# A change to a kernel

A Trainium2 kernel in Tile. Each change is traced through the code before it is run; then its result is given, and at the end why.

## The inputs

From the reference program:

~~~python
D_MODEL = 1024
BATCH = 1
SEQ = 512
DEPTH = 1
D_MIX = D_MODEL
D_CONF = D_MIX // 4
D_ATT = D_MIX // 4
D_SC = D_MIX // 4
D_POOL = D_MIX - D_CONF - D_ATT - D_SC
HEAD_DIM = 64
N_ATT_HEADS = D_ATT // HEAD_DIM
CONF_KERNEL = 31
SC_KERNEL = 3
POOL_WINDOWS = (2, 4, 8, 16)
N_POOL_GROUPS = len(POOL_WINDOWS)
POOL_GROUP_DIM = D_POOL // N_POOL_GROUPS
D_FF = 4 * D_MODEL
D_PLE = 256
Q_BLOCK = 128
EPS = 1e-6
SPLITS = (2 * D_CONF, D_ATT, D_ATT, D_ATT, N_ATT_HEADS, D_SC, D_SC, D_SC, D_POOL)
D_IN = sum(SPLITS)
SPLIT_IDX = tuple(int(s) for s in np.cumsum(SPLITS)[:-1])
HQ_A = 8
HKV_A = 2
DH_A = 64
WINDOW = 128
BLOCK_A = 128
H_B = 4
DK_B = 128
DV_B = 256
GK_RANK = 16
GATE_NORMALIZER = 16.0
CHUNK_B = 64
SUB_B = 16
D_FF_2 = 2816
CONV_W = 3
QA_W = HQ_A * DH_A
KVA_W = HKV_A * DH_A
QKB_W = H_B * DK_B
VB_W = H_B * DV_B
SPLITS_2 = (QA_W, KVA_W, KVA_W, QKB_W, QKB_W, VB_W, VB_W, GK_RANK, D_MODEL, D_MODEL)
_drawn_inputs = setup_inputs
def setup_inputs(seed=0):
    out = dict(first_inputs(seed))
    for name, value in second_inputs(seed + 1).items():
        if name != "x":
            out[name + "_2"] = value
    return out
def setup_inputs(seed=0):
    import zlib
    import numpy as np
    out = dict(_drawn_inputs(seed))
    spreads = {}
    factors = {'b_forget': 8.0,
     'conf_ln_g': 3.285,
     'conf_ln_b': 8.0,
     'pool_scale': 2.877,
     'g_ple_pre': 5.432,
     'ln_mix_g_2': 3.074,
     'q_norm_g_2': 8.0,
     'k_norm_g_2': 8.0,
     'sinks_2': 200.0,
     'b_gk_2': 7.726,
     'gla_norm_g_2': 7.176,
     'ln_ffn_g_2': 2.71,
     'conv_b_2': 8.0}
    for name, (base, spread) in spreads.items():
        noise = np.random.default_rng([zlib.crc32(name.encode()), seed]).standard_normal(out[name].shape)
        drawn = base * np.exp(spread * noise) if base else spread * noise
        out[name] = jnp.asarray(drawn.astype(out[name].dtype))
    for name, factor in factors.items():
        out[name] = (out[name] * factor).astype(out[name].dtype)
    return out
~~~

## The kernel

This version passes the check below. Parts that the changes do not touch are left out, as marked.

~~~python
import itertools
from contextlib import ExitStack
import numpy as np
import concourse.bacc as bacc
import concourse.bass as bass
import concourse.tile as tile
from concourse import mybir
from concourse.bass_utils import run_bass_kernel_spmd
F32 = mybir.dt.float32
F32R = mybir.dt.float32r
BF16 = mybir.dt.bfloat16
U8 = mybir.dt.uint8
I32 = mybir.dt.int32
AF = mybir.ActivationFunctionType
ALU = mybir.AluOpType
AX = mybir.AxisListType
P = 128
S = 512
D = 1024
KT = D // P
NB = S // P
EPS = 1e-6
NEG = -1.0e30
CONF_KERNEL = 31
POOL_WINDOWS = (2, 4, 8, 16)
D_FF = 4096
HT = D_FF // P
D_FF_2 = 2816
HT2 = D_FF_2 // P
HCUT = (0, 11, 22, 32)
LEVELS = (64, 32, 16, 8, 4, 2, 1)
Z1 = dict(conf_a=0, conf_b=256, q=512, k=768, v=1024, f=1280, sc_h=1284, sc_b=1540, sc_c=1796, pool=2052)
Z2 = dict(qa=0, ka=512, va=640, qb=768, kb=1280, vb=1792, rb=2816, gk=3840, ga=3856, gb=4880)
_PRM = [
# ... lines 35 to 40 left out
PRM = {}
# ... lines 42 to 45 left out
NPRM = _o
def _range(c, n=P):
    return tuple(range(c, c + n))
def weight_plan():
    plan = []
    def chunk(name, blocks, pool=False):
        plan.append((name, blocks, pool))
    def kouter(name, tiles, ks, per=2, pool=0):
        for n, i in enumerate(range(0, len(ks), per)):
            chunk(name, [(k, c) for k in ks[i : i + per] for c in tiles], pool and n % pool == pool - 1)
    def mtile(name, c, ks, per=8, pool=False):
        for i in range(0, len(ks), per):
            chunk(name, [(k, c) for k in ks[i : i + per]], pool)
# ... lines 59 to 75 left out
    def ple(i):
        chunk("p", [(k, _range(0, S)) for k in range(2)])
        chunk("w_ple_proj", [(k, _range(m * P)) for m in range(4 * i, 4 * i + 4) for k in range(2)])
# ... lines 79 to 93 left out
    def head(h):
        if h:
            chunk("w_in_2", [(k, _range(z["vb"] + 256 * h, 256)) for k in range(4)])
            chunk("w_in_2", [(k, _range(z["vb"] + 256 * h, 256)) for k in range(4, 8)])
        mtile("w_in_2", _range(z["qb"] + h * P), k8)
        mtile("w_in_2", _range(z["kb"] + h * P), k8)
    def gate(h):
        for m in (2 * h, 2 * h + 1):
            mtile("w_in_2", _range(z["rb"] + m * P), k8)
# ... lines 103 to 130 left out
PLAN = weight_plan()
CHUNK_COLS = [sum(len(c) for _, c in blocks) for _, blocks, _ in PLAN]
NWT = sum(CHUNK_COLS) * P
WMAX = max(CHUNK_COLS)
RAW_BUFS = 3
SPL_BUFS = 3
LOAD_AHEAD = 4
SPLIT_AHEAD = 2
class SumSq:
    def __init__(self, bd):
        self.bd, self.parts = bd, []
        self.a = None
    def add(self, src, scale=1.0, last=False, eng=None):
        bd = self.bd
        if self.a is None:
            self.a = bd.sp.tile([P, S], F32, tag="acc", name=bd.name("acc"), bufs=2)
            self.parts.append(self.a)
            bd.nc.scalar.activation(self.a, src, AF.Square, scale=scale)
            return
        q = bd.sp.tile([P, S], F32, tag="sq", name=bd.name("sq"), bufs=2)
        bd.nc.scalar.activation(q, src, AF.Square, scale=scale)
        if last:
            self.parts.append(q)
        else:
            (eng or bd.nc.vector).tensor_tensor(self.a, self.a, q, ALU.add)
class Builder:
    def __init__(self, tc, A, ctx):
        self.tc, self.nc, self.A, self.ctx = tc, tc.nc, A, ctx
        self.n = 0
        self.const = ctx.enter_context(tc.tile_pool(name="const", bufs=1))
        self.wp = ctx.enter_context(tc.tile_pool(name="wp", bufs=1))
        self.sp = ctx.enter_context(tc.tile_pool(name="sp", bufs=1))
        self.raws, self.spl = [], []
        self.wpos = 0
        self.clock, self.tasks = 0.0, []
    def name(self, s):
        self.n += 1
        return f"{s}_{self.n}"
    def load_consts(self):
        nc, A, c = self.nc, self.A, self.const
        def ld(n, shape, dt=F32):
            t = c.tile(shape, dt, name=n)
            nc.scalar.dma_start(t, A[n])
            return t
        warm = c.tile([P, 1], F32, name="warm0")
# ... lines 176 to 180 left out
        self.ones = c.tile([P, P], F32, name="ones")
        nc.vector.memset(self.ones, 1.0)
        self.eps = c.tile([P, 1], F32, name="eps")
        nc.vector.memset(self.eps, EPS)
    def load_more_consts(self):
        nc, A, c = self.nc, self.A, self.const
        def ld(n, shape, dt=F32):
            t = c.tile(shape, dt, name=n)
            nc.sync.dma_start(t, A[n])
            return t
        tmp = self.wp.tile([P, WMAX], F32, tag="raw", name="masks", bufs=RAW_BUFS)
        nc.sync.dma_start(tmp[:, :960], A["masks"])
        self.identb = c.tile([P, P], BF16, name="identb")
        nc.vector.tensor_copy(self.identb, self.ident)
        self.cmask = c.tile([P, P], BF16, name="cmask")
        nc.vector.tensor_copy(self.cmask, tmp[:, 0:128])
        self.smask = c.tile([P, 256], BF16, name="smask")
        nc.vector.tensor_copy(self.smask, tmp[:, 128:384])
        self.lmask = c.tile([P, 7 * 256 + 512], U8, name="lmask")
        for i, (o, w) in enumerate([(384 + 64 * i, 64) for i in range(7)] + [(832, 128)]):
            nc.vector.tensor_copy(
                self.lmask[:, i * 256 : i * 256 + NB * w].rearrange("p (c k) -> p c k", c=NB),
# ... lines 203 to 205 left out
        self.hconf = c.tile([P, 2 * CONF_KERNEL], F32, name="hconf")
        nc.vector.tensor_scalar(self.hconf, self.p("conf_dw"), 0.5, None, ALU.mult)
        self.hlg = c.tile([P, 2], F32, name="hlg")
        nc.vector.tensor_scalar(self.hlg, self.p("conf_ln_g"), 0.5, None, ALU.mult)
        self.hlb = c.tile([P, 2], F32, name="hlb")
        nc.vector.tensor_scalar(self.hlb, self.p("conf_ln_b"), 0.5, None, ALU.mult)
        self.hple = c.tile([P, 8], F32, name="hple")
        nc.vector.tensor_scalar(self.hple, self.p("g_ple_post"), 0.5, None, ALU.mult)
        self.gqk = c.tile([P, 1], F32, name="gqk")
        nc.vector.tensor_tensor(self.gqk, self.p("gq"), self.p("gk"), ALU.mult)
    def p(self, n, i=None, w=1):
        o, tot = PRM[n]
        if i is None:
            return self.prm[:, o : o + tot]
        return self.prm[:, o + i : o + i + w]
    def _dma(self, i):
        cols = CHUNK_COLS[i]
        off = sum(CHUNK_COLS[:i]) * P
        raw = self.wp.tile([P, WMAX], F32, tag="raw", name=f"raw{i}", bufs=RAW_BUFS)
        self.nc.sync.dma_start(
            raw[:, :cols], self.A["wst"][off : off + cols * P].rearrange("(p c) -> p c", p=P)
        )
        self.raws.append(raw)
    def _split(self, i):
        nc = self.nc
        cols = CHUNK_COLS[i]
        hi = self.wp.tile([P, WMAX], F32R, tag="whi", name=f"whi{i}", bufs=SPL_BUFS)
        lo = self.wp.tile([P, WMAX], F32R, tag="wlo", name=f"wlo{i}", bufs=SPL_BUFS)
        raw = self.raws[i]
        with self.tc.high_priority():
            nc.scalar.activation(hi[:, :cols], raw[:, :cols], AF.Copy)
            eng = nc.gpsimd if PLAN[i][2] else nc.vector
            eng.tensor_tensor(lo[:, :cols], raw[:, :cols], hi[:, :cols].bitcast(F32), ALU.subtract)
        self.spl.append((hi, lo))
    def prefetch(self):
        while len(self.raws) < min(len(PLAN), self.wpos + LOAD_AHEAD):
            self._dma(len(self.raws))
        while len(self.spl) < min(len(PLAN), self.wpos + SPLIT_AHEAD):
            self._split(len(self.spl))
    def nextw(self, ahead=True):
        i = self.wpos
        self.wpos += 1
        if ahead:
            self.prefetch()
        while len(self.raws) <= i:
            self._dma(len(self.raws))
        while len(self.spl) <= i:
            self._split(len(self.spl))
        hi, lo = self.spl[i]
        out, c = [], 0
        for _, cols in PLAN[i][1]:
            out.append((hi[:, c : c + len(cols)], lo[:, c : c + len(cols)]))
            c += len(cols)
        return out
    def spawn(self, delay, gen):
        task = [self.clock + delay, gen]
        self.tasks.append(task)
        return task
    def tick(self, us):
        self.clock += us
        for task in list(self.tasks):
            if task[0] <= self.clock:
                self._step(task)
    def _step(self, task):
        d = next(task[1], None)
        if d is None:
            self.tasks.remove(task)
        else:
            task[0] = self.clock + d
    def finish(self, task):
        while task in self.tasks:
            self._step(task)
    def mm3(self, ps, w, x, first, last, **kw):
        mm = self.nc.tensor.matmul
        (wh, wl), (xh, xl) = w, x
        mm(ps, wl, xh, start=first, stop=False, **kw)
        mm(ps, wh, xh, start=False, stop=False, **kw)
        mm(ps, wh, xl, start=False, stop=last, **kw)
    def mm3_tok(self, ps, x, w, first, last):
        mm = self.nc.tensor.matmul
        (wh, wl), (xh, xl) = w, x
        mm(ps, xh, wl, start=first, stop=False)
        mm(ps, xh, wh, start=False, stop=False)
        mm(ps, xl, wh, start=False, stop=last)
    def mm(self, *a, **k):
        self.nc.tensor.matmul(*a, **k)
    def kouter(self, nm, xs, ks=range(8), per=2):
        pss = [self.mmps() for _ in range(nm)]
        ks = list(ks)
        mm = self.nc.tensor.matmul
        for i in range(0, len(ks), per):
            w = self.nextw()
            for a, k in enumerate(ks[i : i + per]):
                first, last = i + a == 0, i + a == len(ks) - 1
                xh, xl = xs[k]
                for m in range(nm):
                    wh, wl = w[a * nm + m]
                    mm(pss[m], wl, xh, start=first, stop=False)
                    mm(pss[m], wh, xh, start=False, stop=False)
                self.tick(nm * 0.43)
                for m in range(nm):
                    wh, wl = w[a * nm + m]
                    mm(pss[m], wh, xl, start=False, stop=last)
                self.tick(nm * 0.215)
        return pss
    def mtile(self, xs, ks=range(8), per=8):
        ps = self.mmps()
        ks = list(ks)
        for i in range(0, len(ks), per):
            w = self.nextw()
            for a, k in enumerate(ks[i : i + per]):
                self.mm3(ps, w[a], xs[k], i + a == 0, i + a == len(ks) - 1)
                self.tick(0.645)
        return ps
    def split(self, src, hi, lo, scale=None):
        nc = self.nc
        h32 = hi.bitcast(F32)
        if scale is None:
            nc.scalar.activation(hi, src, AF.Copy)
            nc.vector.tensor_tensor(lo, src, h32, ALU.subtract)
        else:
            nc.scalar.activation(hi, src, AF.Copy if isinstance(scale, float) else AF.Identity, scale=scale)
            nc.vector.scalar_tensor_tensor(lo, src, scale, h32, ALU.mult, ALU.subtract)
    def rsqrt(self, r, src, scale):
        V = self.nc.vector
        w = src.shape[1]
        x, t = (self.sp.tile([P, w], F32, tag=f"nr{i}{w}", name=self.name("nr"), bufs=2) for i in "xt")
        V.tensor_scalar(x, src, scale, EPS, ALU.mult, ALU.add)
        V.tensor_scalar(r.bitcast(I32), x.bitcast(I32), -0.5, float(0x5F1FFFF9), ALU.mult, ALU.add)
        for c, d in ((-0.703952253, 0.703952253 * 2.38924456), (-0.50000016, 1.50000047)):
            V.tensor_tensor(t, r, r, ALU.mult)
            V.scalar_tensor_tensor(t, t, c, x, ALU.mult, ALU.mult)
            V.scalar_tensor_tensor(r, t, d, r, ALU.add, ALU.mult)
    def rstd_tok(self, parts, scale, sel=None, n=1, tag="rc", ptag="aux", sqrt=False):
        nc = self.nc
        sel = self.ones[:, :1] if sel is None else sel
        ps = self.aux("st", ptag)
        for i, a in enumerate(parts):
            for b in range(NB):
                self.mm(
                    ps[:, b * n : (b + 1) * n], a[:, b * P : (b + 1) * P], sel, start=(i == 0 and b == 0),
                    stop=(i == len(parts) - 1), skip_group_check=True,
                )
        r = self.sp.tile([P, NB * n], F32, tag=tag, name=self.name(tag), bufs=3)
        if sqrt:
            nc.scalar.activation(r, ps[:, : NB * n], AF.Sqrt, bias=self.eps, scale=scale)
            nc.vector.reciprocal(r, r)
        else:
            self.rsqrt(r, ps[:, : NB * n], scale)
        return r
    def bcast(self, r, ptag="aux"):
        nc = self.nc
        ps = self.aux("bc", ptag)
        dg = self.sp.tile([P, S], F32, tag="dg", name=self.name("dg"), bufs=1)
        idb = self.ident.rearrange("p (o k) -> p o k", o=1).to_broadcast([P, 2, P])
        for i in range(2):
            s = slice(i * 256, i * 256 + 256)
            rb = r[:, 2 * i : 2 * i + 2].rearrange("p (b o) -> p b o", o=1).to_broadcast([P, 2, P])
            nc.vector.tensor_tensor(dg[:, s].rearrange("p (b k) -> p b k", b=2), idb, rb, ALU.mult)
            self.mm(ps[:, s], self.ones, dg[:, s], start=True, stop=True)
        return ps
    def bcast_sb(self, r, ptag="aux"):
        ps = self.bcast(r, ptag)
        R = self.sp.tile([P, S], F32, tag="rst", name=self.name("R"), bufs=2)
        self.nc.scalar.activation(R, ps, AF.Copy)
        return R
    def rchain(self, sq, scale, ptag="aux", sqrt=False):
        self.rc = self.rstd_tok(sq.parts, scale, ptag=ptag, sqrt=sqrt)
        yield 1.2 if sqrt else 2.4
        self.R = self.bcast_sb(self.rc, ptag)
    def sumsq(self):
        return SumSq(self)
    def pair(self, pool, tag, bufs):
        hi = pool.tile([P, S], F32R, tag=tag + "h", name=self.name(tag + "h"), bufs=bufs)
        lo = pool.tile([P, S], F32R, tag=tag + "l", name=self.name(tag + "l"), bufs=bufs)
        return hi, lo
    def psum_phase(self, ctx, name, **tags):
        self.banks, self.cycle = {}, itertools.cycle(["mm"])
        for tag, bufs in tags.items():
            pool = self.tc.tile_pool(name=name + tag, bufs=bufs, space=bass.MemoryType.PSUM, reuse_waits="tile")
            self.banks[tag] = ctx.enter_context(pool)
    def aux(self, what, tag="aux"):
        return self.banks[tag].tile([P, S], F32, tag=tag, name=self.name(what))
    def mmps(self):
        return self.aux("mm", next(self.cycle))
    def post_norm(self, sq, mg, gpost, gpre, spill=None, fill=None):
        nc = self.nc
        sq2 = self.sumsq()
        xs = []
        V, SC = nc.vector, nc.scalar
        E = mybir.EngineType
        with self.tc.manual_schedule(engines={E.DVE, E.Activation, E.PE}):
            fill = fill() if fill else iter(())
            ev = [next(fill, None)]
            r = self.rstd_tok(sq.parts, 1.0 / D, ptag="sw", sqrt=True)
            ev.append(next(fill, None))
            R = self.bcast(r, "sw")
            ev += fill
            for m in range(8):
                if m < len(ev) and ev[m]:
                    ev[m]()
                V.scalar_tensor_tensor(mg[m], mg[m], gpost[:, m : m + 1], R, ALU.mult, ALU.mult)
                V.tensor_tensor(self.h[m], self.h[m], mg[m], ALU.add)
                hi, lo = self.pair(self.xp, "x", 8)
                xs.append((hi, lo))
                SC.activation(hi, self.h[m], AF.Identity, scale=self.p(gpre, m))
                if m:
                    self.lo_split(m - 1, xs, gpre)
                if spill is not None:
                    nc.sync.dma_start(spill[m], self.h[m])
            self.lo_split(7, xs, gpre)
        for m in range(8):
            sq2.add(self.h[m], eng=nc.gpsimd)
        return xs, sq2
    def lo_split(self, m, xs, gpre):
        hi, lo = xs[m]
        self.nc.vector.scalar_tensor_tensor(lo, self.h[m], self.p(gpre, m), hi.bitcast(F32), ALU.mult, ALU.subtract)
    def block1_mixer(self):
        nc, A = self.nc, self.A
        V, SC = nc.vector, nc.scalar
        hip = self.tc.high_priority
        with self.tc.tile_pool(name="m1", bufs=1) as pl, ExitStack() as ctx:
            self.psum_phase(ctx, "ps1", mm=4, lg=2, pt=1, aux=1)
            def t(tag, bufs, shape=None, dt=F32):
                return pl.tile(shape or [P, S], dt, tag=tag, name=self.name(tag), bufs=bufs)
            xs = []
            sq = self.sumsq()
            for k in range(8):
                hi, lo = self.pair(self.xp, "x", 8)
                self.split(self.h[k], hi, lo, self.p("g_mix_pre", k))
                xs.append((hi, lo))
            for k in range(8):
                sq.add(self.h[k], last=(k == 7))
            rc = self.rstd_tok(sq.parts, 1.0 / D)
            R = self.bcast_sb(rc)
            mix = [None] * 8
            pb0, pa0, pb1, pa1 = self.kouter(4, xs, per=1)
            conv = []
            for i, (pb, pa) in enumerate(((pb0, pa0), (pb1, pa1))):
                th, ga = t("s", 4), t("s", 4)
                up = t("pad", 4, [P, S + 32])
                nc.gpsimd.memset(up[:, :30], 0.0)
                with hip():
                    V.tensor_tensor(th, pb, R, ALU.mult)
                    V.tensor_tensor(ga, pa, R, ALU.mult)
                SC.activation(th, th, AF.Tanh, scale=0.5)
                V.scalar_tensor_tensor(up[:, 30 : 30 + S], th, 1.0, ga, ALU.add, ALU.mult)
                conv.append(up)
            self.load_more_consts()
            wpool = t("wpool", 1, [P, 256])
            nc.sync.dma_start(wpool, A["wpool"])
            one256 = t("one256", 1, [P, P])
            V.memset(one256, 1.0 / 256.0)
# ... lines 459 to 461 left out
            for b in range(NB):
                ps = self.mmps()[:, :260]
                for k in range(8):
                    xh, xl = xs[k]
                    self.mm3_tok(ps, (xh[:, b * P : b * P + P], xl[:, b * P : b * P + P]), w[k], k == 0, k == 7)
                with hip():
                    SC.activation(vtok[:, b, :], ps[:, :256], AF.Identity, scale=rc[:, b : b + 1])
                    V.scalar_tensor_tensor(
                        lf[:, b, :], ps[:, 256:260], rc[:, b : b + 1], self.p("b_forget", 0, 4), ALU.mult, ALU.add
# ... lines 471 to 475 left out
            lfp = t("lfp", 1, [P, NB, P])
            nc.gpsimd.memset(lfp, 0.0)
            V.scalar_tensor_tensor(lfp[:, :, 0:128:32], lf, 0.0, l1, ALU.min, ALU.subtract)
            psc = self.aux("psc")
# ... lines 480 to 545 left out
            for i in range(2):
# ... lines 547 to 574 left out
                self.mm(ps, wpool[:, i * P : (i + 1) * P], d, start=True, stop=True)
                mix[6 + i] = self.pair(pl, "mix", 4)
                self.split(ps, *mix[6 + i], self.p("pool_scale", i))
            us = []
# ... lines 579 to 586 left out
            for i in range(2):
                self.mm(pm, one256, us[i], start=(i == 0), stop=(i == 1))
            sq = self.sumsq()
            for i in range(2):
                V.tensor_tensor(us[i], us[i], pm, ALU.subtract)
                sq.add(us[i], last=(i == 1))
            Rc = self.bcast(self.rstd_tok(sq.parts, 1.0 / 256, ptag="lg"), "lg")
            ys = []
            for i in range(2):
                u = us[i]
                V.tensor_tensor(u, u, Rc, ALU.mult)
                th = t("s", 4)
                SC.activation(th, u, AF.Tanh, scale=self.hlg[:, i : i + 1], bias=self.hlb[:, i : i + 1])
                V.tensor_scalar(u, u, self.p("conf_ln_g", i), self.p("conf_ln_b", i), ALU.mult, ALU.add)
                V.scalar_tensor_tensor(th, th, 1.0, u, ALU.add, ALU.mult)
# ... lines 602 to 605 left out
            for m in range(2):
                ps = self.aux("pw", "lg")
                for k in range(2):
                    self.mm3(ps, w[2 * m + k], ys[k], k == 0, k == 1)
                mix[m] = self.pair(self.xp, "x", 8)
                self.split(ps, *mix[m])
            mg = [self.mgp.tile([P, S], F32, tag="mg", name=self.name("mg"), bufs=8) for _ in range(8)]
            sq = self.sumsq()
            def evac(m, ps):
                sq.add(ps, last=(m == 7))
                SC.activation(mg[m], ps, AF.Copy)
                if m == 4:
                    w = self.sp.tile([P, 1], F32, name="warm1")
                    SC.activation(w, mg[m][:, :1], AF.Sqrt, bias=self.eps, scale=0.0)
# ... lines 620 to 625 left out
    def block1_mlp(self, sq, mg, spill):
        nc, A = self.nc, self.A
        V, SC = nc.vector, nc.scalar
        hip = self.tc.high_priority
        with self.tc.tile_pool(name="f1", bufs=1, reuse_waits="tile") as pl, ExitStack() as ctx:
            self.cycle = itertools.cycle(["mm"] * 4 + ["gl"] * 2)
            ctx.enter_context(self.tc.manual_schedule(engines={mybir.EngineType.PE}))
            def t(tag, bufs, shape=None, dt=F32):
                return pl.tile(shape or [P, S], dt, tag=tag, name=self.name(tag), bufs=bufs)
            pe = []
            def ple_proj():
                p_ = self.nextw()
                w = self.nextw(False)
                for m in range(4):
                    ps = self.mmps()
                    for k in range(2):
                        self.mm3(ps, w[2 * m + k], p_[k], k == 0, k == 1)
                    e = t("pe", 8)
                    pe.append(e)
                    yield lambda e=e, ps=ps: SC.activation(e, ps, AF.Copy)
            xs, sq = self.post_norm(sq, mg, self.p("g_mix_post"), "g_mlp_pre", fill=ple_proj)
            mg = [self.mgp.tile([P, S], F32, tag="mg", name=self.name("mg"), bufs=8) for _ in range(8)]
            def up_evac(ps):
                a = t("s", 3)
                V.scalar_tensor_tensor(a, ps, 0.0, R, ALU.max, ALU.mult)
                SC.activation(a, a, AF.Square)
                pr = self.pair(pl, "hid", HCUT[1])
                self.split(a, *pr)
                return pr
            hid = {}
            rt = self.spawn(19.0, self.rchain(sq, 1.0 / D, "sw", True))
            pss = self.kouter(4, xs)
            pss.append(self.mtile(xs))
            self.finish(rt)
            R = self.R
            sq = self.sumsq()
            for i, ps in enumerate(pss):
                hid[i] = up_evac(ps)
            for c in range(len(HCUT) - 1):
# ... lines 665 to 668 left out
                for m in range(8):
                    ps = self.mtile(hid, ks, 6)
                    if c == 0:
                        SC.activation(mg[m], ps, AF.Copy)
                    else:
                        V.tensor_tensor(mg[m], mg[m], ps, ALU.add)
                    if c == len(HCUT) - 2:
                        sq.add(mg[m], last=(m == 7))
            xs, sq = self.post_norm(sq, mg, self.p("g_mlp_post"), "g_ple_pre", fill=ple_proj)
            rt = self.spawn(19.0, self.rchain(sq, 1.0 / D, "sw", True))
            pss = self.kouter(4, xs)
            pss.append(self.mtile(xs))
            self.finish(rt)
            R = self.R
            sq = self.sumsq()
            def gate_evac(m, ps):
                a = t("s", 3)
                V.tensor_tensor(a, ps, R, ALU.mult)
                SC.activation(a, a, AF.Tanh, scale=0.5)
                V.scalar_tensor_tensor(pe[m], a, 1.0, pe[m], ALU.add, ALU.mult)
                sq.add(pe[m], 0.5, eng=nc.gpsimd)
            for m, ps in enumerate(pss):
                gate_evac(m, ps)
            gate_evac(5, self.mtile(xs))
            st, bc = self.aux("st", "sw"), self.aux("bc", "sw")
            dg = self.sp.tile([P, S], F32, tag="dg", name=self.name("dg"), bufs=1)
            r = self.sp.tile([P, NB], F32, tag="rc", name=self.name("rc"), bufs=3)
            parts = sq.parts + [self.sp.tile([P, S], F32, tag="sq", name=self.name("sq"), bufs=2) for _ in range(2)]
            idb = self.ident.rearrange("p (o k) -> p o k", o=1).to_broadcast([P, 2, P])
            def sums(i, hf):
                for b in (2 * hf, 2 * hf + 1):
                    self.mm(
                        st[:, b : b + 1], parts[i][:, b * P : (b + 1) * P], self.ones[:, :1], start=(i == 0 and b == 0),
                        stop=(i == 2), skip_group_check=True,
                    )
            def first_sums():
                sums(0, 0)
                sums(0, 1)
                yield from ()
            def chain(hf):
                s = slice(256 * hf, 256 * hf + 256)
                sums(1, hf)
                sums(2, hf)
                rb = r[:, 2 * hf : 2 * hf + 2]
                self.rsqrt(rb, st[:, 2 * hf : 2 * hf + 2], 1.0 / D)
                V.tensor_tensor(
                    dg[:, s].rearrange("p (b k) -> p b k", b=2), idb,
                    rb.rearrange("p (b o) -> p b o", o=1).to_broadcast([P, 2, P]), ALU.mult,
                )
                yield 2.2
                self.mm(bc[:, s], self.ones, dg[:, s], start=True, stop=True)
            def norm(m, s):
                V.scalar_tensor_tensor(pe[m][:, s], pe[m][:, s], self.hple[:, m : m + 1], bc[:, s], ALU.mult, ALU.mult)
                V.tensor_tensor(self.h[m][:, s], self.h[m][:, s], pe[m][:, s], ALU.add)
                hi, lo = xs2[m]
                SC.activation(hi[:, s], self.h[m][:, s], AF.Identity, scale=self.p("ln_mix_g", m))
                V.scalar_tensor_tensor(
                    lo[:, s], self.h[m][:, s], self.p("ln_mix_g", m), hi[:, s].bitcast(F32), ALU.mult, ALU.subtract
                )
            halves = (slice(0, 256), slice(256, 512))
            self.spawn(6.0, first_sums())
            w = [self.nextw(), self.nextw()]
            last = [(m, self.mmps(), t("s", 3)) for m in (6, 7)]
            xs2 = [self.pair(self.xp, "x", 8) for _ in range(8)]
            order = ctx.enter_context(ExitStack())
            order.enter_context(self.tc.manual_schedule(engines={mybir.EngineType.DVE}))
            for hf, s in enumerate(halves):
                for m, ps, a in last:
                    for k in range(8):
                        self.mm3(ps[:, s], w[m - 6][k], [x[:, s] for x in xs[k]], k == 0, k == 7)
                        self.tick(0.323)
                    if hf and m == 7:
                        self.finish(first)
                        norm(0, halves[0])
                    V.tensor_tensor(a[:, s], ps[:, s], R[:, s], ALU.mult)
                    SC.activation(a[:, s], a[:, s], AF.Tanh, scale=0.5)
                    V.scalar_tensor_tensor(pe[m][:, s], a[:, s], 1.0, pe[m][:, s], ALU.add, ALU.mult)
                    SC.activation(parts[m - 5][:, s], pe[m][:, s], AF.Square, scale=0.5)
                task = self.spawn(2.0, chain(hf))
                if hf == 0:
                    first = task
            xs = xs2
            for m in range(1, 4):
                norm(m, halves[0])
            zqp = [self.mmps() for _ in range(4)]
            w = self.nextw() + self.nextw()
            for s in halves:
                if s is halves[1]:
                    self.finish(task)
                    for m in range(4):
                        norm(m, s)
                    for m in range(4, 8):
                        norm(m, slice(0, S))
                    order.close()
                    sq = self.sumsq()
                    for m in range(8):
                        sq.add(self.h[m], eng=nc.gpsimd)
                        nc.sync.dma_start(spill[m], self.h[m])
                for k in range(4):
                    for m in range(4):
                        self.mm3(
                            zqp[m][:, s], w[4 * k + m], [x[:, s] for x in xs[k]], k == 0 and s is halves[0], False,
                            skip_group_check=True,
                        )
                    self.tick(1.29)
            for k in (4, 6):
                w = self.nextw()
                for a in range(2):
                    for m in range(4):
                        self.mm3(zqp[m], w[4 * a + m], xs[k + a], False, k + a == 7, skip_group_check=True)
            return xs, sq, zqp
    def block2_mixer(self, xs, sq, zqp, spill):
        nc, A = self.nc, self.A
        V, SC = nc.vector, nc.scalar
        hp = self.tc.high_priority
        with ExitStack() as ctx:
            pl = ctx.enter_context(self.tc.tile_pool(name="m2", bufs=1, reuse_waits="tile"))
            self.cycle = itertools.cycle(["mm"])
            gctx = ctx.enter_context(ExitStack())
            gl = gctx.enter_context(self.tc.tile_pool(name="m2g", bufs=1, reuse_waits="tile"))
            def t(tag, dt=F32):
                return (pl if tag in "wy" else gl).tile([P, S], dt, tag=tag, name=self.name(tag), bufs=BUFS2[tag])
            def g_(tag, bufs, shape, dt=F32):
                return gl.tile(shape, dt, tag=tag, name=self.name(tag), bufs=bufs)
            def tok_group(dst, n, per):
                pss = [self.mmps()[:, :n] for _ in range(NB)]
                for i in range(0, 8, per):
                    w = self.nextw()
                    for a in range(per):
                        k = i + a
                        xh, xl = xs[k]
                        for b in range(NB):
                            s = slice(b * P, (b + 1) * P)
                            self.mm3_tok(pss[b], (xh[:, s], xl[:, s]), w[a], k == 0, k == 7)
                with hp():
                    for b in range(NB):
                        SC.activation(dst[:, b, :], pss[b], AF.Identity, scale=rc[:, b : b + 1])
            zq, zk = [t("w") for _ in range(4)], t("w")
            rc = self.rstd_tok(sq.parts, 1.0 / D, ptag="gl")
            R = self.bcast_sb(rc, "gl")
            vt = g_("vt", 1, [P, NB, 400])
            tok_group(vt, 400, 2)
            pg = self.aux("pg", "gl")
            for b in range(NB):
# ... lines 813 to 816 left out
            for x in kts:
                nc.gpsimd.memset(x, 0.0)
            pr_ = self.aux("pr_", "sw")
            for j in range(4):
                with hp():
                    V.tensor_tensor(zq[j], zqp[j], R, ALU.mult)
                sq = t("w")
                SC.activation(sq, zq[j], AF.Square)
                for n in range(NB):
                    c = n * 8 + j * 2
                    self.mm(pr_[:, c : c + 2], sq[:, n * P : (n + 1) * P], self.bsel, start=True, stop=True)
            ps = self.mtile(xs)
            with hp():
                V.tensor_tensor(zk, ps, R, ALU.mult)
            sq = t("w")
            SC.activation(sq, zk, AF.Square)
            rq = self.sp.tile([P, 32], F32, tag="rq", name="rq", bufs=1)
            self.rsqrt(rq, pr_[:, :32], 1.0 / 64)
            V.tensor_scalar(rq, rq, 0.125, None, ALU.mult)
            rk = self.rstd_tok([sq], 1.0 / 64, self.bsel, 2, "rk", "sw")
            dg = self.sp.tile([P, S], F32, tag="dg", name=self.name("dg"), bufs=1)
            pk = self.aux("pk", "sw")
            for b in range(NB):
                s = slice(b * P, (b + 1) * P)
                for g in range(2):
                    V.tensor_scalar(dg[:, g * 256 : g * 256 + P], self.ident, rk[:, 2 * b + g : 2 * b + g + 1], None, ALU.mult)
                    self.mm(pk[64 * g : 64 * g + 64, s], self.ones[:, :64], dg[:, g * 256 : g * 256 + P], start=True, stop=True)
            V.scalar_tensor_tensor(zk, zk, self.gqk, pk, ALU.mult, ALU.mult)
            ya = [t("ya") for _ in range(4)]
            def head_in(h):
                if h == 0:
                    vh = [vt[:, c, 144:400] for c in range(NB)]
                else:
                    vb = g_("vb", 2, [P, NB, 256])
                    tok_group(vb, 256, 4)
# ... lines 852 to 859 left out
                ps = self.aux("gk", "gl")
                self.mm(ps, self.wgk[:, h * P : (h + 1) * P], gkT, start=True, stop=True)
                l1 = t("gt")
                SC.activation(l1, ps, AF.Abs, bias=self.p("b_gk", h))
# ... lines 864 to 867 left out
                for c in range(NB):
                    s = slice(c * P, (c + 1) * P)
                    V.tensor_tensor_scan(b_[:, s], self.ones, l1[:, s], 0.0, ALU.mult, ALU.add)
                return q, k, b_, vh
            def gla_head(h, q, k, b, vh):
                at = t("at")
                nc.gpsimd.memset(at, 0.0)
                ps = self.aux("lv", "gl")
                for c in range(NB):
                    s = slice(c * P, (c + 1) * P)
                    self.mm(ps[:, s], k[:, s], q[:, s], start=True, stop=True)
                V.copy_predicated(at, self.lmask[:, 7 * 256 :], ps)
                for li, B in enumerate(LEVELS):
                    nb = S // (2 * B)
                    def halves(x):
                        v = x.rearrange("p (n two b) -> p n two b", two=2, b=B)
                        return v[:, :, 0, :], v[:, :, 1, :]
                    def packed(x):
                        return x.rearrange("p (n b) -> p n b", b=B)
                    b0, b1 = halves(b)
                    r = b0[:, :, B - 1 : B].to_broadcast([P, nb, B])
                    q1 = halves(q)[1]
                    eq = g_("eq", 2, [P, 256])
                    V.tensor_tensor(packed(eq), b1, r, ALU.subtract)
                    SC.activation(eq, eq, AF.Exp, scale=1.0 / 16)
                    V.tensor_tensor(packed(eq), q1, packed(eq), ALU.mult)
                    if B > 1:
                        ek, kt = g_("ek", 2, [P, 256]), kts[li % 2]
                        V.tensor_tensor(packed(ek), b0, r, ALU.subtract)
                        SC.activation(ek, ek, AF.Exp, scale=-1.0 / 16)
                        V.tensor_tensor(halves(kt)[0], halves(k)[0], packed(ek), ALU.mult)
                    else:
                        kt = k
                    ps = self.aux("lv", "gl")
                    for c in range(NB):
                        self.mm(ps[:, c * 64 : c * 64 + 64], kt[:, c * P : (c + 1) * P], eq[:, c * 64 : c * 64 + 64], start=True, stop=True)
                    V.copy_predicated(halves(at)[1], packed(self.lmask[:, li * 256 : li * 256 + 256]), packed(ps[:, :256]))
                qe = t("gt")
                SC.activation(qe, b, AF.Exp, scale=1.0 / 16)
# ... lines 907 to 950 left out
            def head_gate(h):
                for e in range(2):
                    ps = self.mtile(xs)
                    z_, th = t("gz"), t("y")
                    with hp():
                        V.tensor_tensor(z_, ps, R, ALU.mult)
                        SC.activation(th, z_, AF.Tanh, scale=0.5)
                    V.scalar_tensor_tensor(th, th, 1.0, z_, ALU.add, ALU.mult)
                    y.append(th)
# ... lines 960 to 1013 left out
            def sig_gate():
                ps = self.mtile(xs)
                g = t("w")
                with hp():
                    V.tensor_tensor(g, ps, R, ALU.mult)
                    SC.activation(g, g, AF.Tanh, scale=0.5)
                return g
# ... lines 1021 to 1053 left out
            mp = ctx.enter_context(self.tc.tile_pool(name="m2m", bufs=1, reuse_waits="tile"))
            hp2 = self.ctx.enter_context(self.tc.tile_pool(name="hp2", bufs=1, side="right", reuse_waits="tile"))
            for m in range(8):
                h = hp2.tile([P, S], F32, name=f"hb{m}")
# ... lines 1058 to 1075 left out
            def evac(m, ps):
                V.tensor_tensor(self.h[m], self.h[m], ps, ALU.add)
                pr = self.pair(self.xp, "x", 8)
                self.split(self.h[m], *pr, self.p("ln_ffn_g", m))
                xs2.append(pr)
                sq.add(self.h[m], last=(m == 7))
# ... lines 1082 to 1086 left out
    def block2_ffn(self, xs, sq):
        nc, A = self.nc, self.A
        V, SC = nc.vector, nc.scalar
        with self.tc.tile_pool(name="f2", bufs=1, reuse_waits="tile") as pl, ExitStack() as ctx:
            self.psum_phase(ctx, "ps4", mm=7, aux=1)
            def t(tag, bufs, shape=None, dt=F32):
                return pl.tile(shape or [P, S], dt, tag=tag, name=self.name(tag), bufs=bufs)
# ... lines 1094 to 1111 left out
            R = self.bcast_sb(self.rstd_tok(sq.parts, 1.0 / D))
# ... lines 1113 to 1127 left out
def build(tc, A):
    nc = tc.nc
    with ExitStack() as ctx:
        bd = Builder(tc, A, ctx)
        dr = ctx.enter_context(tc.tile_pool(name="dr", bufs=1, space=bass.MemoryType.DRAM))
        spill = [dr.tile([P, S], F32, name=f"spill{m}") for m in range(8)]
        bd.xp = ctx.enter_context(tc.tile_pool(name="xp", bufs=1))
        bd.load_consts()
        with tc.tile_pool(name="hp", bufs=1) as hp, tc.tile_pool(name="mgp", bufs=1) as bd.mgp:
            bd.h = []
            for k in range(8):
                h = hp.tile([P, S], F32, name=f"h{k}")
# ... lines 1140 to 1146 left out
        xs, sq = bd.block2_mixer(xs, sq, zqp, spill)
# ... lines 1148 to 1150 left out
def _layout(i):
    f = np.float32
    g = {k: np.asarray(v) for k, v in i.items()}
    W = {
# ... lines 1155 to 1162 left out
    for (name, blocks, _), cols in zip(PLAN, CHUNK_COLS):
# ... lines 1164 to 1169 left out
    def tiles(x):
        x = x.reshape(-1, x.shape[-1] // P, P)
        return x.transpose(2, 1, 0).reshape(P, -1)
    def rep(x):
        return np.repeat(x.reshape(1, -1), P, 0)
# ... lines 1175 to 1180 left out
    prm = dict(
# ... lines 1182 to 1186 left out
        ln_mix_g=tiles(g["ln_mix_g_2"]), gq=np.tile(g["q_norm_g_2"][0], 2)[:, None], gk=np.tile(g["k_norm_g_2"][0], 2)[:, None],
# ... lines 1188 to 1212 left out
def kernel(**inputs):
    arrays = _layout(inputs)
    nc = bacc.Bacc("TRN2", target_bir_lowering=False, num_devices=1)
    A = {n: nc.dram_tensor(n, a.shape, mybir.dt.from_np(a.dtype), kind="ExternalInput").ap() for n, a in arrays.items()}
    A["out"] = nc.dram_tensor("out", (8, P, S), F32, kind="ExternalOutput").ap()
    with tile.TileContext(nc, schedule_with_timeline_sim=True) as tc:
        build(tc, A)
    r = run_bass_kernel_spmd(nc, [arrays], core_ids=[0])
    return np.ascontiguousarray(r.results[0]["out"].reshape(1, D, S).transpose(0, 2, 1))
~~~

## The check

Each version is built for the chip and then run in the instruction-level simulator with its race detector on. The run must end, and the outputs must be finite and agree with the reference within bounds. A version can fail by a data race, a semaphore race, a deadlock, NaN or inf, wrong values, a read of memory that it has not written, or a refusal by the build. The simulator fills memory that was never written with NaN and refuses most reads of bytes that still belong to an earlier tile. Tile gives a tile its slot at its first write; tiles of one tag take their slots in the order in which the code first writes them, while other ready work may be reordered; a deadlock over slots is found when the kernel is built.

## Change 1, to the kernel above

~~~diff
--- before.py
+++ after.py
@@ -326,7 +326,7 @@
         else:
             nc.scalar.activation(hi, src, AF.Copy if isinstance(scale, float) else AF.Identity, scale=scale)
             nc.vector.scalar_tensor_tensor(lo, src, scale, h32, ALU.mult, ALU.subtract)
-    def rsqrt(self, r, src, scale):
+    def rsqrt(self, r, src, scale, between=lambda: None):
         V = self.nc.vector
         w = src.shape[1]
         x, t = (self.sp.tile([P, w], F32, tag=f"nr{i}{w}", name=self.name("nr"), bufs=2) for i in "xt")
@@ -334,8 +334,11 @@
         V.tensor_scalar(r.bitcast(I32), x.bitcast(I32), -0.5, float(0x5F1FFFF9), ALU.mult, ALU.add)
         for c, d in ((-0.703952253, 0.703952253 * 2.38924456), (-0.50000016, 1.50000047)):
             V.tensor_tensor(t, r, r, ALU.mult)
+            between()
             V.scalar_tensor_tensor(t, t, c, x, ALU.mult, ALU.mult)
+            between()
             V.scalar_tensor_tensor(r, t, d, r, ALU.add, ALU.mult)
+            between()
     def rstd_tok(self, parts, scale, sel=None, n=1, tag="rc", ptag="aux", sqrt=False):
         nc = self.nc
         sel = self.ones[:, :1] if sel is None else sel
@@ -710,73 +713,101 @@
                 sums(1, hf)
                 sums(2, hf)
                 rb = r[:, 2 * hf : 2 * hf + 2]
-                self.rsqrt(rb, st[:, 2 * hf : 2 * hf + 2], 1.0 / D)
+                self.rsqrt(rb, st[:, 2 * hf : 2 * hf + 2], 1.0 / D, between)
                 V.tensor_tensor(
                     dg[:, s].rearrange("p (b k) -> p b k", b=2), idb,
                     rb.rearrange("p (b o) -> p b o", o=1).to_broadcast([P, 2, P]), ALU.mult,
                 )
                 yield 2.2
                 self.mm(bc[:, s], self.ones, dg[:, s], start=True, stop=True)
-            def norm(m, s):
+            def upd(m, s):
                 V.scalar_tensor_tensor(pe[m][:, s], pe[m][:, s], self.hple[:, m : m + 1], bc[:, s], ALU.mult, ALU.mult)
                 V.tensor_tensor(self.h[m][:, s], self.h[m][:, s], pe[m][:, s], ALU.add)
+                SC.activation(xs2[m][0][:, s], self.h[m][:, s], AF.Identity, scale=self.p("ln_mix_g", m))
+            def lo(m, s):
                 hi, lo = xs2[m]
-                SC.activation(hi[:, s], self.h[m][:, s], AF.Identity, scale=self.p("ln_mix_g", m))
                 V.scalar_tensor_tensor(
                     lo[:, s], self.h[m][:, s], self.p("ln_mix_g", m), hi[:, s].bitcast(F32), ALU.mult, ALU.subtract
                 )
-            halves = (slice(0, 256), slice(256, 512))
-            self.spawn(6.0, first_sums())
+            def gate_a(m, s):
+                V.tensor_tensor(last[m - 6][1][:, s], last[m - 6][0][:, s], R[:, s], ALU.mult)
+                SC.activation(last[m - 6][1][:, s], last[m - 6][1][:, s], AF.Tanh, scale=0.5)
+            def gate_b(m, s):
+                V.scalar_tensor_tensor(pe[m][:, s], last[m - 6][1][:, s], 1.0, pe[m][:, s], ALU.add, ALU.mult)
+                SC.activation(parts[m - 5][:, s], pe[m][:, s], AF.Square, scale=0.5)
+            def gate_mm(m, s):
+                for k in range(8):
+                    self.mm3(last[m - 6][0][:, s], w[m - 6][k], [x[:, s] for x in xs[k]], k == 0, k == 7)
+                    self.tick(0.323)
+            def between():
+                f = next(rest, None)
+                if f:
+                    f()
+            rest = iter(())
+            ha, hb = slice(0, 256), slice(256, 512)
+            self.spawn(5.0, first_sums())
             w = [self.nextw(), self.nextw()]
-            last = [(m, self.mmps(), t("s", 3)) for m in (6, 7)]
-            xs2 = [self.pair(self.xp, "x", 8) for _ in range(8)]
+            last = [(self.mmps(), t("s", 3)) for m in (6, 7)]
             order = ctx.enter_context(ExitStack())
             order.enter_context(self.tc.manual_schedule(engines={mybir.EngineType.DVE}))
-            for hf, s in enumerate(halves):
-                for m, ps, a in last:
-                    for k in range(8):
-                        self.mm3(ps[:, s], w[m - 6][k], [x[:, s] for x in xs[k]], k == 0, k == 7)
-                        self.tick(0.323)
-                    if hf and m == 7:
-                        self.finish(first)
-                        norm(0, halves[0])
-                    V.tensor_tensor(a[:, s], ps[:, s], R[:, s], ALU.mult)
-                    SC.activation(a[:, s], a[:, s], AF.Tanh, scale=0.5)
-                    V.scalar_tensor_tensor(pe[m][:, s], a[:, s], 1.0, pe[m][:, s], ALU.add, ALU.mult)
-                    SC.activation(parts[m - 5][:, s], pe[m][:, s], AF.Square, scale=0.5)
-                task = self.spawn(2.0, chain(hf))
-                if hf == 0:
-                    first = task
-            xs = xs2
-            for m in range(1, 4):
-                norm(m, halves[0])
+            for m in (6, 7):
+                gate_mm(m, ha)
+                gate_a(m, ha)
+                gate_b(m, ha)
+            task = self.spawn(1.3, chain(0))
+            gate_mm(6, hb)
+            gate_a(6, hb)
+            gate_mm(7, hb)
+            self.finish(task)
+            xs2 = [self.pair(self.xp, "x", 8) for _ in range(8)]
+            upd(0, ha)
+            gate_b(6, hb)
+            upd(1, ha)
+            lo(0, ha)
+            gate_a(7, hb)
+            upd(2, ha)
+            gate_b(7, hb)
+            lo(1, ha)
             zqp = [self.mmps() for _ in range(4)]
             w = self.nextw() + self.nextw()
-            for s in halves:
-                if s is halves[1]:
-                    self.finish(task)
-                    for m in range(4):
-                        norm(m, s)
-                    for m in range(4, 8):
-                        norm(m, slice(0, S))
-                    order.close()
-                    sq = self.sumsq()
-                    for m in range(8):
-                        sq.add(self.h[m], eng=nc.gpsimd)
-                        nc.sync.dma_start(spill[m], self.h[m])
-                for k in range(4):
-                    for m in range(4):
-                        self.mm3(
-                            zqp[m][:, s], w[4 * k + m], [x[:, s] for x in xs[k]], k == 0 and s is halves[0], False,
-                            skip_group_check=True,
-                        )
-                    self.tick(1.29)
+            def start(k, s):
+                for m in range(4):
+                    self.mm3(
+                        zqp[m][:, s], w[4 * k + m], [x[:, s] for x in xs2[k]], k == 0 and s is ha, False,
+                        skip_group_check=True,
+                    )
+                self.tick(1.29)
+            rest = iter([lambda: lo(2, ha), lambda: upd(3, ha), lambda: lo(3, ha)])
+            for k in range(2):
+                start(k, ha)
+            task = self.spawn(0.0, chain(1))
+            self.tick(0.0)
+            for f in rest:
+                f()
+            for k in range(2, 4):
+                start(k, ha)
+            self.finish(task)
+            upd(0, hb)
+            for m in range(1, 4):
+                upd(m, hb)
+                lo(m - 1, hb)
+            for m in range(4, 8):
+                upd(m, slice(0, S))
+                lo(m - 1, hb if m == 4 else slice(0, S))
+            lo(7, slice(0, S))
+            order.close()
+            sq = self.sumsq()
+            for m in range(8):
+                sq.add(self.h[m], eng=nc.gpsimd)
+                nc.sync.dma_start(spill[m], self.h[m])
+            for k in range(4):
+                start(k, hb)
             for k in (4, 6):
                 w = self.nextw()
                 for a in range(2):
                     for m in range(4):
-                        self.mm3(zqp[m], w[4 * a + m], xs[k + a], False, k + a == 7, skip_group_check=True)
-            return xs, sq, zqp
+                        self.mm3(zqp[m], w[4 * a + m], xs2[k + a], False, k + a == 7, skip_group_check=True)
+            return xs2, sq, zqp
     def block2_mixer(self, xs, sq, zqp, spill):
         nc, A = self.nc, self.A
         V, SC = nc.vector, nc.scalar
~~~

### Trace

1. The diff in order. `rsqrt` gains a callback `between`, default no-op, called six times. `chain` passes it. `norm` splits into `upd` (pe, h, hi half of `xs2`) and `lo` (lo half). `gate_a`, `gate_b`, `gate_mm` replace the inline gate body. `first_sums` is spawned at 5.0 instead of 6.0, and chain(0) at 1.3 instead of 2.0. The `xs2` pairs (tags "xh"/"xl", 8 slots) are made after the last gate matmul. Chain(1) is started by `self.tick(0.0)` after `start(1, ha)`. `start` and the k=4..7 loop read `xs2`, and `xs2` is returned. PSUM tiles touched: the two gate banks, `zqp`, `st`, `bc`.

2. Names. Do the closures resolve to what is meant when called? `chain` refers to `between`, bound before any tick can step the chain. `rest = iter(())` is bound before chain(0), so `next(rest, None)` gives None there. `gate_mm` reads `w[m - 6]`, and its four calls precede `w = self.nextw() + self.nextw()`. `start` reads the new 16-entry `w`, with index 4*k+m up to 15, and its last call precedes the k=4 reassignment. `last` now holds pairs (ps, a), and `[0]`/`[1]` match. In function `lo` the assignment `hi, lo = xs2[m]` is local. `gate_mm` needs the old `xs`, which is no longer rebound. All resolve.

3. Timer for `first_sums`. Must `sums(0, ...)` precede `sums(1, ...)`, since it alone has `start=(i == 0 and b == 0)`? Counting from the spawn, 15 ticks give 4.845 and 16 give 5.168, so it runs on the last tick of `gate_mm(7, ha)`. Chain(0) is spawned only after that call. The first matmul clears the bits of `st`'s bank; columns 1 to 3 then find clear bits and overwrite. i=1 and i=2 add, as the Trainium skill on PSUM states for matmuls with and without `first_mm`. Its input `parts[0]` comes from gates 0 to 5, all emitted earlier.

4. Timer for chain(0). It is due at 5.168+1.3=6.468. Four ticks into `gate_mm(6, hb)` the clock is 6.460 and the fifth gives 6.783, so it runs there. `sums(1, 0)` and `sums(2, 0)` read the ha columns of `parts[1]` and `parts[2]`, written by `gate_b(6, ha)` and `gate_b(7, ha)` before. After `yield 2.2` it is due at 8.983; tick 12 gives 9.044, inside `gate_mm(7, hb)`, and the `bc` ha matmul is issued. `self.finish(task)` then finds it gone, and `upd(0, ha)` comes after the writer of `bc[:, ha]`.

5. Vector order against tensor order, both fixed. Vector: gate_b(7,ha), rsqrt and dg of half 0, gate_a(6,hb), upd(0,ha), gate_b(6,hb), upd(1,ha), lo(0,ha), gate_a(7,hb), upd(2,ha), gate_b(7,hb), lo(1,ha). Tensor: gate 6 hb with the sums in its middle, gate 7 hb with the `bc` matmul in its middle. Half-0 rsqrt waits on sums that precede the rest of gate 6 hb. The `bc` matmul waits on dg, and dg waits on nothing later than those sums. No edge points back.

6. Slots of `xs2`. Can `upd(0, ha)` write a pair still read by the gates? All eight slots hold `xs`, whose last readers are the matmuls of `gate_mm(7, hb)`. Those are already emitted, so the release covers them. They need no vector work later than dg and the evacuations before it. `lo(0, ha)` therefore waits only on tensor work that can finish. First writes of hi go 0,1,2,3,4..7, and lo the same.

7. Chain(1) with work inserted. Before it, `start(0, ha)` needs upd/lo 0 and `start(1, ha)` needs upd/lo 1, all earlier. Then `spawn(0.0)` and `tick(0.0)` satisfy `task[0] <= self.clock`. The sums read `parts[1]`/`parts[2]` hb, from `gate_b(6, hb)` and `gate_b(7, hb)`. In rsqrt the first three callbacks issue lo(2,ha), upd(3,ha), lo(3,ha), and the other three find the iterator empty. These touch h, pe, xs2 and bc ha, never `x`, `t` or `r`, so the Newton arithmetic is unchanged. `for f in rest` has nothing left. `start(2, ha)` and `start(3, ha)` follow with their four inputs written.

8. Second step of chain(1). It is due 2.2 later; start(2) and start(3) add 2.58, so the `bc[:, hb]` matmul goes after start(3). Every ha-only read of `bc` is emitted before it, so Tile orders bank `bc`. Its start flag clears bits, not data, so `bc[:, ha]` still serves `upd(4..7, slice(0, S))`.

9. Coverage of halves. upd ha is 0,1,2,3 and hb is 0..3; 4..7 are full. lo ha is 0,1,2,3. lo hb is 0,1,2 in the first loop and 3 at m=4. lo full is 4,5,6 at m=5..7, then `lo(7, slice(0, S))`. Each half of each tile is written once, and `start(k, hb)` and the k=4..7 matmuls come later. `h` is complete before `sq.add` and the spill.

10. Accumulation in `zqp`. `start(0, ha)` clears each bank once. With hb, `s is ha` is false, so the first hb matmul finds clear bits and overwrites. k=4..7 then adds over all 512 columns. In the gate banks, hb's start at k=0 clears bits after the ha sum is complete; its data stays, and Tile makes the hb writes wait for the read in `gate_a(m, ha)`.

11. Weight splits. Could `w = self.nextw() + self.nextw()` inside the fixed vector order stall? Call the first of these chunks i. The pair issues splits i+2 and i+3. Split i+2 takes the slot of gate 7's weights, all of whose readers are emitted. Split i+3 takes chunk i's slot, read by `start(k, hb)`, which depends on later vector work. Which engine does it hangs on a flag in `weight_plan`, partly left out. In the earlier text the same split also preceded chain(1)'s rsqrt and the hb `norm` calls, on which the hb matmuls depended. The change adds no edge to this relation: the same chunk, slot and readers remain.

12. Other slots. `dg` is one tile written in two halves and unchanged in size. rsqrt's temporaries have two slots, enough for both chains. `last` takes two "s" slots of three, as in the earlier text. `sq` tiles in the last sum wait for the matmuls on `parts`, issued before. The new calls use the same engines and operand kinds as the replaced ones.

13. Weighing. Nothing found fails on the printed lines. The riskiest new access is `lo(2, ha)`/`upd(3, ha)` inside chain(1)'s rsqrt, feeding `start(2, ha)` and `start(3, ha)`; emission before `for k in range(2, 4)` closes it, and the sums it waits behind precede start(2) on the tensor queue. The residual risk is the unseen split engine of step 11. The forecast is that the version passes.

Verdict before the run: it passes the check (chance of passing: 90 in 100).

### Result

The version passed the check.

## Why change 1 passed

A near version read memory that it had not written, or went out of bounds:

~~~text
RuntimeError: Attempt to read data for sbuf tensor xh_510_4795 (id: 763) accessed memory that's potentially conflicting with
  - xh_451_4337 (line 382, 
~~~

From that version to this one:

~~~diff
--- before.py
+++ after.py
@@ -723,5 +723,4 @@
             def upd(m, s):
                 V.scalar_tensor_tensor(pe[m][:, s], pe[m][:, s], self.hple[:, m : m + 1], bc[:, s], ALU.mult, ALU.mult)
-                between()
                 V.tensor_tensor(self.h[m][:, s], self.h[m][:, s], pe[m][:, s], ALU.add)
                 SC.activation(xs2[m][0][:, s], self.h[m][:, s], AF.Identity, scale=self.p("ln_mix_g", m))
~~~

The place most easily broken is `lo(3, ha)`, which reads the hi half that `upd(3, ha)` writes through `SC.activation(xs2[m][0][:, s], ...)`. Both come from one iterator, `rest`. The `between()` calls in `rsqrt` draw from it before the loop `for f in rest` does, and that loop finds nothing left: the first call draws `lo(2, ha)`, the second the whole of `upd(3, ha)` and the third `lo(3, ha)`. The list order, with `upd` running to its end before the next draw, puts the write before the read.

The near version adds `between()` inside `upd`, after its first vector instruction. The second draw enters `upd(3, ha)`, and the nested call draws `lo(3, ha)` at once, before that `SC.activation`. `lo` then reads a tile with no first write, in a slot last held by a tile of the previous eight. The message fits: a read of `xh_510_4795` conflicts with `xh_451_4337`. The earlier `upd` calls meet `rest = iter(())` and the later ones an exhausted iterator, so only tile 3 is exposed; that `xh_510_4795` is tile 3 is likely, since the message gives no index.

The deciding rule, that bytes still belonging to an earlier tile may not be read, comes from the stated check and the message; the order comes from the code.

On a chip. No chip run of this version is shown, and a pass in the simulator leaves that open.

The trace in hindsight. The forecast was right. Step 7 decided it: it lists the draws as lo(2,ha), upd(3,ha), lo(3,ha), with three callbacks left empty. It never says outright that `lo(3, ha)` needs the hi write in `upd(3, ha)`, and step 13 names the neighbouring risk, the inputs of `start(2, ha)`. The recount agrees: 4.845 and 5.168, 6.468 against 6.460 and 6.783, 8.983 against 9.044, 2.58, index 15. Step 11 rested on `weight_plan`, partly left out; the pass settles that this split neither deadlocks the build nor stalls the simulated run. The trace named no second fault.

To carry over. When deferred work is drawn from a shared iterator by a callback, check whether any drawn item itself calls the callback, and trace whether a reader can then be emitted before the write its own predecessor has yet to issue.
